# A change to a kernel

A Trainium2 kernel in raw Bass. Each change is traced through the code before it is run; then its result is given, and at the end why.

## The inputs

From the reference program:

~~~python
D_MODEL = 1024
BATCH = 1
SEQ = 512
DEPTH = 1
DEC_BATCH = 8
DEC_SEQ = 4
PAST_LEN = 4096
PAGE_SIZE = 128
ML_HEADS = 4
ML_DK = 128
ML_DV = 128
GLA_HEADS = 4
GLA_DK = 64
GLA_DV = 128
GLA_RANK = 16
GLA_TAU = 16.0
MIX_WIDTH = ML_HEADS * ML_DV + GLA_HEADS * GLA_DV
CHUNK = 64
N_MEM = 256
XA_HEADS = 4
XA_DH = D_MODEL // XA_HEADS
D_FF = 2816
EPS = 1e-6
IN_SIZES = (ML_HEADS * ML_DK, ML_HEADS * ML_DK, ML_HEADS * ML_DV, ML_HEADS, ML_HEADS, ML_HEADS * ML_DV,
            GLA_HEADS * GLA_DK, GLA_HEADS * GLA_DK, GLA_HEADS * GLA_DV, GLA_RANK, GLA_HEADS * GLA_DV)
D_IN = sum(IN_SIZES)
kernel_name = 'hymba_mlstm_gla_macaron_memxattn_step'
~~~

The reference program's inputs, by name, type and shape:

~~~text
x_prompt: float32 [1, 512, 1024]
x_sample: float32 [8, 4, 1024]
mem_prompt: float32 [1, 256, 1024]
cache_mem_k: float32 [1, 8, 256, 4, 256]
cache_mem_v: float32 [1, 8, 256, 4, 256]
state_mlstm_c: float32 [1, 8, 4, 128, 128]
state_mlstm_n: float32 [1, 8, 4, 128]
state_mlstm_m: float32 [1, 8, 4]
state_gla_s: float32 [1, 8, 4, 64, 128]
ffn1_norm_g: float32 [1, 1024]
ffn1_w_gate: float32 [1, 1024, 2816]
ffn1_w_up: float32 [1, 1024, 2816]
ffn1_w_down: float32 [1, 2816, 1024]
mix_norm_g: float32 [1, 1024]
w_in: float32 [1, 1024, 3608]
mlstm_b_i: float32 [1, 4]
mlstm_b_f: float32 [1, 4]
mlstm_out_g: float32 [1, 512]
gla_w_a2: float32 [1, 16, 256]
gla_b_a: float32 [1, 256]
gla_out_g: float32 [1, 512]
w_out: float32 [1, 1024, 1024]
xattn_norm_g: float32 [1, 1024]
mem_norm_g: float32 [1, 1024]
xattn_w_q: float32 [1, 1024, 1024]
xattn_w_k: float32 [1, 1024, 1024]
xattn_w_v: float32 [1, 1024, 1024]
xattn_w_o: float32 [1, 1024, 1024]
ffn2_norm_g: float32 [1, 1024]
ffn2_w_gate: float32 [1, 1024, 2816]
ffn2_w_up: float32 [1, 1024, 2816]
ffn2_w_down: float32 [1, 2816, 1024]
final_norm_g: float32 [1024]
~~~

## The kernel

This version passes the check below. Parts that the changes do not touch are left out, as marked.

~~~python
import concourse.bass as bass
from concourse import mybir
from contextlib import ExitStack
D = 1024
ND = D // 128
TP, B, TS = 512, 8, 4
NS = B * TS
T = TP + NS
HT = T // 2
FF = 2816
NF = FF // 128
H, DK, DV, GK = 4, 128, 128, 64
L = 128
NC = TP // L
MEM = 256
EPS = 1e-6
RANK = 16
LEVELS = 6
TAU = 16.0
Z_GA, Z_GATE, Z_GQ, Z_GK, Z_GV, Z_MQ, Z_MK, Z_MV, Z_MO, Z_GG, NZ = 0, 1, 2, 4, 6, 10, 14, 18, 22, 26, 30
# ... lines 21 to 26 left out
G_FFN1, G_MIX, G_XA, G_MEM, G_FFN2, G_FIN, G_ML, G_GLA, G_BA, N_GAIN = 0, 8, 16, 24, 32, 40, 48, 52, 56, 58
KV_RING = 5
LOG_EXP = "natural_log_exp_and_others"
UNIT = 1024
F32, F32R = mybir.dt.float32, mybir.dt.float32r
ALU, ACT, AX = mybir.AluOpType, mybir.ActivationFunctionType, mybir.AxisListType
def build(nc, a, o):
    ctx = ExitStack()
    with ctx:
        sems = {}
        def sem(name):
            if name not in sems:
                sems[name] = ctx.enter_context(nc.semaphore(name))
            return sems[name]
        base = (nc.sbuf_base + 63) // 64 * 64
        AT_X = base
        AT_XN = AT_X + ND * T * 4
        AT_H = AT_XN + 2 * ND * T * 4
        AT_W = AT_H + 2 * NF * T * 4
        AT_MISC = AT_W + 8 * UNIT * 4
        END = AT_MISC + 32000
        def at(name, shape, offset, dt=F32):
            size = 4
            for n in shape[1:]:
                size *= n
            assert offset + size <= END, name
            return nc.alloc_sbuf_tensor_at(name, shape, dt, offset=offset), (offset + size + 31) // 32 * 32
        x, _ = at("x", [128, ND, T], AT_X)
        xn_hi, p = at("xn_hi", [128, ND, T], AT_XN, F32R)
# ... lines 56 to 61 stand in the diff
            t_, p = at(f"raw{n}", [128, UNIT], p)
            raw.append(t_)
        for n in range(2):
            t_, p = at(f"w_hi{n}", [128, UNIT], p, F32R)
            w_hi.append(t_)
            t_, p = at(f"w_lo{n}", [128, UNIT], p, F32R)
# ... lines 68 to 71 left out
        gains, p = at("gains", [128, N_GAIN], p)
        rinv, p = at("rinv", [128, T], p)
        acc, p = at("acc", [128, T], p)
        sq, sig, hf = [], [], []
        AT_SQ = p
        for n in range(2):
            t_, p = at(f"sq{n}", [128, T], p)
            sq.append(t_)
            t_, p = at(f"sig{n}", [128, T], p)
            sig.append(t_)
            t_, p = at(f"hf{n}", [128, T], p)
# ... lines 83 to 100 left out
        for n in range(2):
            t_, p = at(f"kv_out{n}", [128, 2, 512], p)
            kv_out.append(t_)
        assert p <= AT_W
        z, p = at("z", [128, NZ, T], AT_H)
        rows, p = at("rows", [H, 8, T], p)
        R_U, R_W, R_B, R_M, R_WI, R_EM, R_WL, R_T = range(8)
# ... lines 108 to 124 stand in the diff
        kw_tok, p = at("kw_tok", [128, H, DK], p)
        gk_tok, p = at("gk_tok", [128, 2, 128], p)
        gv_tok, p = at("gv_tok", [128, H, DV], p)
        hinv = [at(f"hinv{n}", [128, 2, TP], p + n * 2 * TP * 4)[0] for n in range(2)]
        ew, p = at("ew", [128, H, L], p)
# ... lines 130 to 135 left out
        for n in range(H - 1):
            t_, p = at(f"ring{n}", [128, B, DV], p)
# ... lines 138 to 151 left out
        for n in range(2):
            t_, p = at(f"v_own{n}", [2 * NS, B, DV], p)
            v_own.append(t_)
        s_nrow, _ = at("s_nrow", [NS, DK], AT_H + NZ * T * 4 + 8 * T * 4)
        s_nrow2, _ = at("s_nrow2", [NS, DK], AT_H + NZ * T * 4 + 8 * T * 4 + 512)
        p2 = AT_H + NZ * T * 4 + 8 * T * 4 + 1024
        gk_pair, p2 = at("gk_pair", [2 * NS, 2, 128], p2)
        gv_pair, p2 = at("gv_pair", [2 * NS, 2, DV], p2)
        p2 = AT_H + Z_MK * T * 4
        q_pitch, s_pitch = NS + TS, 2 * NS + TS
# ... lines 162 to 167 stand in the diff
        p = AT_H
        xq, p = at("xq", [128, ND, T], p)
        kv = []
        for n in range(KV_RING):
            t_, p = at(f"kv{n}", [128, 2, D], p)
            kv.append(t_)
        kT = []
        for n in range(2):
            t_, p = at(f"kT{n}", [128, ND, MEM], p)
            kT.append(t_)
        prob, probT = [], []
        for n in range(2):
            t_, p = at(f"prob{n}", [128, H, MEM], p)
            prob.append(t_)
            t_, p = at(f"probT{n}", [128, ND, 128], p)
            probT.append(t_)
        q_pad, _ = at("q_pad", [128, ND, B, 32], AT_SQ)
        p_pad, _ = at("p_pad", [128, 2, H, B, NS], AT_H + (ND * T + KV_RING * 2 * D + 2 * ND * MEM + H * MEM) * 4)
        s_av = probT[1]
        xmx, p = at("xmx", [128, 3 * H], p)
        assert p <= AT_W
        yf, p = at("yf", [128, ND, T], AT_H)
        y_tok, p = at("y_tok", [128, NC + 1, D], p)
        assert p <= AT_W
        ps = ctx.enter_context(nc.psum_tensor("ps", [128, 8, 512], F32))
# ... lines 193 to 206 left out
        def level_mask(n):
            return const[:, C_LEVEL + 64 * n:C_LEVEL + 64 * n + 64]
# ... lines 209 to 214 left out
        def head(j):
            return z[:, Z_MQ + j, :] if j < H else z[:, Z_GV + j - H, :]
# ... lines 217 to 223 left out
        U_UP1, B_UP1 = 16, 5
        U_DN1, B_DN1 = U_UP1 + 2 * NF, B_UP1 + 2 * NF
        B_N2 = B_DN1 + ND
        U_IN, B_IN = U_DN1 + 3 * ND, B_N2 + 1
        U_OUT, B_OUT = U_IN + NZ, B_IN + NZ
        B_N3 = B_OUT + ND
        assert B_IN % 4 == 2
        U_XQ, B_XQ = U_OUT + ND, B_N3 + 1
        U_XO, B_XO = U_XQ + ND, B_XQ + ND
        B_N4 = B_XO + ND
        U_UP2, B_UP2 = U_XO + ND, B_N4 + 1
# ... lines 235 to 245 left out
        DN_K = [(0, 8), (8, 15), (15, 22)]
# ... lines 247 to 250 left out
        def _(sp):
            raw_ready = [sem(f"raw_ready{n}") for n in range(4)]
            lo_done = sem("lo_done")
# ... lines 254 to 256 left out
            def load(slot, src, free):
# ... lines 258 to 260 left out
                dst = raw[slot][:, 0:kts * cols].rearrange("p (k c) -> p k c", k=kts)
# ... lines 262 to 273 left out
            def load_down(n, u0):
                with sp.Fori(0, 2) as i:
                    for k in range(12):
                        lo, hi = DN_K[k % 3]
# ... lines 278 to 286 left out
            sp.wait_ge(lo_done, U_IN + 1 - 3)
# ... lines 288 to 290 left out
            sp.dma_start(gate_unit[:, :, 32:32 + H], w_in[:, :, COL_MF:COL_MF + H])\
              .then_inc(raw_ready[(U_IN + 1) % 4], 16)
# ... lines 293 to 301 left out
        def _(pool):
# ... lines 303 to 315 left out
            for n in range(4):
                pool.wait_ge(sem("evac"), (1, 2, 4, 5)[n])
                dst = (mem_k_out, mem_v_out)[n // 2][:, :, 512 * (n % 2):512 * (n % 2) + 512]
                pool.dma_start(dst, kv_out[n % 2][:, :, :]).then_inc(sem(f"kv_stored{n % 2}"), 16)
# ... lines 320 to 329 stand in the diff
            s_out = o["gla_s_s"][0].rearrange("b (p r) k v -> p (r k) b v", r=2)
            def load_state(n):
                src = c_in[n] if n < H else s_in[n - H]
                pool.dma_start(ring[n % H][:, :, :], src).then_inc(sem(f"state_in{n % H}"), 16)
            pool.wait_ge(sem("pe_unit"), U_IN + NZ)
# ... lines 335 to 368 left out
            for n in range(H + 2):
                pool.wait_ge(sem("upd_free"), n + 1)
                dst = c_out[n] if n < H else s_out[n - H]
# ... lines 372 to 381 left out
            for n in range(18):
                if n == 0:
                    pool.wait_ge(sem("ym_lo"), 8)
                    pool.wait_ge(sem("kv_stored0"), 32)
                    pool.wait_ge(sem("kv_stored1"), 32)
# ... lines 387 to 391 left out
                if n < 2:
                    src = (mem_k_out, mem_v_out)[n]
                else:
                    src = (a["cache_mem_k"], a["cache_mem_v"])[n // 10][0, (n - 2) % 8]\
                        .rearrange("(mb p) h d -> p mb (h d)", p=128)
                pool.dma_start(kv[n % KV_RING][:, :, :], src).then_inc(sem(f"kv_in{n % KV_RING}"), 16)
            for c in range(NC):
                pool.wait_ge(sem("y_copied"), c + 1)
                pool.dma_start(o["y_prompt"][0, c * L:(c + 1) * L, :], y_tok[:, c, :]).then_inc(sem("y_out"), 16)
# ... lines 401 to 404 left out
        def _(act):
            raw_ready = [sem(f"raw_ready{n}") for n in range(4)]
            pe_unit, evac = sem("pe_unit"), sem("evac")
# ... lines 408 to 412 left out
            def split(u0, i=0, per=0):
                act.wait_ge(raw_ready[u0 % 4], 16 * (u0 // 4 + 1) + i * (4 * per))
                if u0 >= 2:
                    act.wait_ge(pe_unit, i * per + (u0 - 1))
                act.activation(w_hi[u0 % 2][:, :], raw[u0 % 4][:, :], ACT.Copy).then_inc(sem("hi_done"), 1)
            def square(r, src, ready, value, i=0, per=0):
                act.wait_ge(ready, value)
                if r >= 2:
                    act.wait_ge(sem("acc_done"), i * per + (r - 1))
                act.activation(sq[r % 2][:, :], src, ACT.Square).then_inc(sem("sq_done"), 1)
            def norm_inverse(g, buf):
                act.preload_act_table_set(LOG_EXP)
                act.wait_ge(sem("norm_mm"), g + 1)
                act.activation(halves(sig[0][:, :]), pair(buf), ACT.Ln, bias=EPS, scale=1.0 / D).then_inc(evac, 1)
                act.wait_ge(evac, buf + 1)
# ... lines 428 to 439 stand in the diff
                       ("ffn2_norm_g", G_FFN2, 8), ("final_norm_g", G_FIN, 8),
                       ("mem_norm_g", G_MEM, 8), ("mlstm_out_g", G_ML, 4), ("gla_out_g", G_GLA, 4), ("gla_b_a", G_BA, 2)]
            for name, g, n in rows_of:
                src = a[name] if name == "final_norm_g" else a[name][0]
                act.dma_start(gain_rows[g:g + n, :], src.rearrange("(n p) -> n p", p=128))\
# ... lines 445 to 456 left out
            def kv_evac(n, buf, last_unit):
                act.wait_ge(pe_unit, last_unit + 1)
# ... lines 459 to 461 left out
                act.activation(kv_out[n % 2][:, 1, :], ps[:, 2 * (buf % 4) + 1, :], ACT.Copy,
                               scale=mem_r[:, 0, 1:2]).then_inc(evac, 1)
            for u in range(16):
# ... lines 465 to 475 left out
                if 1 <= u <= ND:
                    square(u - 1, x[:, u - 1, :], sem("x_made"), u)
                if u >= ND:
                    norm_hi(G_FFN1, u - ND, sem("gains_made"), 1)
            def ffn_up(n, u0, b0):
                act.preload_act_table(ACT.Sigmoid)
                with act.Fori(0, NF // 2) as i:
                    for k in range(4):
                        j = k // 2
                        if k % 2 == 0:
                            split(u0 + k + 2, i, 4)
                            act.wait_ge(evac, i * 4 + (b0 + k + 1))
                            act.activation(sig[j][:, :], sq[j][:, :], ACT.Sigmoid).then_inc(sem("sig_done"), 1)
# ... lines 489 to 509 stand in the diff
            ffn_down(U_DN1, B_DN1, 8, G_MIX)
            norm_inverse(1, B_N2)
            def level_exp(n):
                act.wait_ge(sem("lv_diff"), n)
                link(act.activation(lv_e[:, :, :], lv_e[:, :, :], ACT.Abs))
                act.activation(lv_e[:, :, :], lv_e[:, :, :], ACT.Exp, scale=-1.0 / TAU).then_inc(sem("lv_exp"), 1)
            for k in range(NZ):
                split(U_IN + k + 2)
                if k == S_DECAY:
# ... lines 519 to 521 left out
                    act.activation(lv_e[:, :, :], lv_e[:, :, :], ACT.Ln, bias=1.0).then_inc(sem("log_decay"), 1)
                if k in S_DIFF:
                    level_exp(S_DIFF.index(k) + 1)
                if k == S_SUM:
                    act.wait_ge(sem("lv_qk"), LEVELS + 1)
                    act.activation(lv_e[:, :, :], decay[:, :, :], ACT.Exp, scale=1.0 / TAU).then_inc(sem("in_exp"), 1)
                if k == S_IN:
                    act.wait_ge(sem("in_diff"), 1)
                    act.activation(lv_e[:, :, :], lv_e[:, :, :], ACT.Exp, scale=1.0 / TAU).then_inc(sem("in_exp"), 1)
# ... lines 531 to 540 left out
            act.wait_ge(evac, B_IN + NZ)
# ... lines 542 to 583 left out
            def head_squares(n):
                for j in (2 * n, 2 * n + 1):
                    if n:
                        act.wait_ge(sem("hn_mm"), j - 1)
                    act.activation(sq[j % 2][:, 0:TP], head(j)[:, 0:TP], ACT.Square).then_inc(sem("hn_sq"), 1)
            def head_inverse(n, mms, src, dst):
                act.wait_ge(sem("hn_mm"), mms)
                act.activation(dst, src, ACT.Ln, bias=EPS, scale=1.0 / DV).then_inc(sem("hn_root"), 1)
                act.wait_ge(sem("hn_root"), n + 1)
                act.activation(dst, dst, ACT.Exp, scale=-0.5).then_inc(sem("hn_inv"), 1)
# ... lines 594 to 601 left out
            act.activation(o_tok[:, :], ps[0:2 * NS, 1, 0:2 * DV], ACT.Copy).then_inc(sem("o_copied"), 1)
# ... lines 603 to 605 left out
            for n, zb in enumerate((Z_MQ, Z_GV)):
                ins = act.activation(heads_of(sq[0], n), z[:, zb:zb + H, TP:T], ACT.Square)
            ins.then_inc(sem("hn_sq"), 1)
            act.wait_ge(sem("hn_y"), 2 * H)
            head_inverse(H, 2 * H + 1, ps[:, 2, 0:2 * H * NS], sig[0][:, 0:2 * H * NS])
# ... lines 611 to 619 stand in the diff
            def exp_rows(n_mx, heads, scores, dst):
                for h in range(heads):
                    ins = act.activation(dst(h), scores(h), ACT.Exp, bias=xmx[:, h:h + 1], scale=1.0 / 16,
# ... lines 623 to 642 left out
            for b in range(B):
# ... lines 644 to 646 left out
                act.activation(kT[(b + 1) % 2][:, 0:4, :], k_banks(2 * b), ACT.Copy).then_inc(sem("kT_act"), 1)
            act.wait_ge(sem("x_max"), NC + 1)
            exp_rows(NC, 1, lambda h: ps[:, 4, 0:MEM], lambda h: prob[0][:, 0, :])
# ... lines 650 to 657 stand in the diff
            for c in range(NC + 1):
                n = L if c < NC else NS
                act.wait_ge(sem("yT_mm"), c + 1)
                q = 2 * (c % 4)
                act.activation(y_tok[0:n, c, :].rearrange("p (b f) -> p b f", b=2), ps[0:n, q:q + 2, :], ACT.Copy)\
                   .then_inc(sem("y_copied"), 1)
        @block.vector
        def _(dve):
            pe_unit, evac = sem("pe_unit"), sem("evac")
# ... lines 667 to 671 left out
            def split(u0, i=0, per=0):
                dve.wait_ge(sem("hi_done"), i * per + (u0 + 1))
                dve.tensor_tensor(w_lo[u0 % 2][:, :], raw[u0 % 4][:, :], w_hi[u0 % 2][:, :].bitcast(F32),
                                  ALU.subtract).then_inc(sem("lo_done"), 1)
            def add_square(r):
                dve.wait_ge(sem("sq_done"), r + 1)
                if r % ND == 0:
                    if r:
                        dve.wait_ge(sem("norm_inv"), r // ND)
                    dve.tensor_copy(acc[:, :], sq[r % 2][:, :]).then_inc(sem("acc_done"), 1)
                else:
# ... lines 683 to 696 stand in the diff
                dve.wait_ge(sem("memT_mm"), 2 * (d // 2) + 2)
                dve.tensor_scalar(mem_f[:, d, :], ps[:, d // 2, MEM * (d % 2):MEM * (d % 2) + MEM],
                                  gains[:, G_MEM + d:G_MEM + d + 1], None, ALU.mult).then_inc(sem("mem_f_done"), 1)
# ... lines 700 to 705 left out
            for u in range(16):
                split(u + 2)
                if u < ND:
# ... lines 709 to 711 left out
                    dve.tensor_copy(x[:, u, TP:T], ps[:, q + 1, 0:NS]).then_inc(sem("x_made"), 1)
                    if u >= 1:
                        add_square(u - 1)
                if u == ND:
                    add_square(u - 1)
                    dve.wait_ge(sem("gain_mm"), 2)
                    dve.tensor_copy(gains[:, :], ps[:, 5, 256:256 + N_GAIN]).then_inc(sem("gains_made"), 1)
# ... lines 719 to 721 left out
            dve.wait_ge(sem("norm_inv"), 1)
            def ffn_up(n, u0, b0):
                p0 = NF * n
                with dve.Fori(0, NF // 2) as i:
                    for k in range(4):
                        j = k // 2
                        if k % 2 == 0:
                            dve.wait_ge(pe_unit, i * 4 + (u0 + k + 1))
                            dve.tensor_tensor(halves(sq[j][:, :]), pair(b0 + k), halves(rinv[:, :]), ALU.mult)\
                               .then_inc(evac, 1)
                            split(u0 + k + 2, i, 4)
                        else:
# ... lines 734 to 740 left out
                            dve.wait_ge(pe_unit, i * 4 + (u0 + k + 1))
                            dve.tensor_tensor(halves(hf[j][:, :]), pair(b0 + k), halves(sig[j][:, :]), ALU.mult)\
                               .then_inc(evac, 1)
# ... lines 744 to 773 stand in the diff
            ffn_down(U_DN1, B_DN1, 8, 1, G_MIX)
            dve.wait_ge(sem("norm_inv"), 2)
            def row(r, lo=0, hi=T):
                return rows[:, r, lo:hi]
# ... lines 778 to 788 left out
            def level_diff(n):
                half = 1 << (n - 1)
                if n >= 2:
                    dve.wait_ge(sem("lv_qk"), n - 1)
                if half <= 16:
                    dst = lv_e[:, :, :].rearrange("p f t -> p (f t)").rearrange("p (b t) -> p b t", t=2 * half)
                    src = decay[:, :, :].rearrange("p f t -> p (f t)").rearrange("p (b t) -> p b t", t=2 * half)
                    dve.tensor_tensor(dst, src, src[:, :, half - 1:half].broadcast_to(list(src.shape)),
                                      ALU.subtract).then_inc(sem("lv_diff"), 1)
                else:
                    dst = lv_e[:, :, 0:TP].rearrange("p f (b t) -> p f b t", t=2 * half)
                    src = decay[:, :, 0:TP].rearrange("p f (b t) -> p f b t", t=2 * half)
                    dve.tensor_tensor(dst, src, src[:, :, :, half - 1:half].broadcast_to(list(src.shape)),
                                      ALU.subtract).then_inc(sem("lv_diff"), 1)
            def level_qk(n):
                if n >= 3:
                    dve.wait_ge(sem("lv_mm"), n - 1)
                dve.wait_ge(sem("lv_exp"), n)
# ... lines 807 to 832 stand in the diff
                    ins = dve.tensor_scalar(gla_a[0:64, :, r::2, 64:128],
                                            ps[0:64, 4 + 2 * (m % 2) + r, :].rearrange("p (c k t) -> p c k t", c=NC, k=2),
                                            GK ** -0.5, None, ALU.mult)
# ... lines 836 to 846 left out
            def into_chunk():
# ... lines 848 to 852 left out
                for n in range(2):
                    src = decay[:, n, 0:TP].rearrange("p (c t) -> p c t", c=NC)
                    dve.tensor_tensor(lv_e[:, n, 0:TP].rearrange("p (c t) -> p c t", c=NC),
                                      src[:, :, L - 1:L].broadcast_to([128, NC, L]), src, ALU.subtract)
                    src = decay[:, n, TP:T].rearrange("p (b t) -> p b t", b=B)
# ... lines 858 to 1057 left out
            for pr in range(2):
# ... lines 1059 to 1061 left out
                dve.wait_ge(sem(f"state_in{pr}"), 32)
                dve.wait_ge(sem("o_s"), pr + 1)
# ... lines 1064 to 1073 left out
            for j in range(2 * H):
                ins = gated(j, TP, T)
            link(ins)
            dve.wait_ge(sem("hn_inv"), H + 1)
            for n, zb in enumerate((Z_MQ, Z_GV)):
                ins = dve.tensor_tensor(z[:, zb:zb + H, TP:T], z[:, zb:zb + H, TP:T], heads_of(sig[0], n), ALU.mult)
# ... lines 1080 to 1097 stand in the diff
                   .then_inc(sem("x_max"), 1)
            def softmax_scale(k, pr, heads):
                dve.wait_ge(sem("x_exp"), k + 1)
# ... lines 1101 to 1143 left out
            for b in range(B):
                ins = dve.tensor_copy(p_pad[:, :, :, b, TS * b:TS * b + TS], p_rows[:, :, :, b, :])
            ins.then_inc(sem("pT_copied"), 1)
            dve.wait_ge(sem("sav_mm"), B)
            dve.tensor_copy(s_av[0:NS, :, :].rearrange("p (h e) f -> p h (e f)", h=H), ps[0:NS, 0:H, 0:256])\
               .then_inc(sem("sav_copied"), 1)
# ... lines 1150 to 1157 stand in the diff
            for d in range(ND):
                dve.scalar_tensor_tensor(out=yf[:, d, :], in0=x[:, d, :], scalar=gains[:, G_FIN + d:G_FIN + d + 1],
                                         in1=rinv[:, :], op0=ALU.mult, op1=ALU.mult).then_inc(sem("yf_done"), 1)
        @block.tensor
        def _(pe):
            pe_unit, evac, lo_done = sem("pe_unit"), sem("evac"), sem("lo_done")
            def mm(out, lhsT, rhs, start=True, stop=True):
                return pe.matmul(out, lhsT, rhs, start=start, stop=stop)
# ... lines 1166 to 1190 left out
            def norm(g, buf):
                pe.wait_ge(sem("acc_done"), 8 * (g + 1))
                if buf >= 4:
                    pe.wait_ge(evac, buf - 3)
                mm(pair(buf)[:, 0, :], ones, acc[:, 0:HT])
                mm(pair(buf)[:, 1, :], ones, acc[:, HT:T]).then_inc(sem("norm_mm"), 1)
            for u in range(16):
# ... lines 1198 to 1201 left out
                pe.wait_ge(lo_done, u + 1)
                if u < 4:
                    pe.wait_ge(sem("mem_lo_done"), 1 + u // 2)
                buf = (u // 4) % 2
                if u == 8:
                    pe.wait_ge(evac, 1)
                if u == 12:
                    pe.wait_ge(evac, 2)
                for kt in range(2):
                    k = 2 * (u % 4) + kt
                    cols = slice(512 * kt, 512 * kt + 512)
                    for mb in range(2):
                        dst, toks = ps[:, 2 * (buf % 4) + mb, :], slice(128 * mb, 128 * mb + 128)
# ... lines 1215 to 1217 left out
                ins.then_inc(pe_unit, 1)
                if u < ND:
                    transpose_x(u)
            def unit(u, buf, hi, lo, k0, nk, first, last, only=None, made=None, base_=0):
                for j in (range(nk) if only is None else (only,)):
                    wh = w_hi[u % 2][:, 128 * j:128 * j + 128]
                    wl = w_lo[u % 2][:, 128 * j:128 * j + 128]
                    for n, (w, m) in enumerate(((wh, hi), (wl, hi), (wh, lo))):
                        if made is not None and n in (0, 2):
                            pe.wait_ge(made[n // 2], base_ + j + 1)
                        for half in range(2):
                            ins = mm(ps[:, 2 * (buf % 4) + half, 0:HT], w, m[:, k0 + j, half * HT:(half + 1) * HT],
# ... lines 1230 to 1254 stand in the diff
                with pe.Fori(0, bodies) as i:
                    for k in range(4):
                        step(k, i)
            def ffn_down(n, u0, b0):
                with pe.Fori(0, 2) as i:
                    for k in range(12):
                        pe.wait_ge(lo_done, i * 12 + (u0 + k + 1))
                        if k % 3 == 0:
                            pe.wait_ge(evac, i * 4 + (b0 + k // 3 - 3))
# ... lines 1264 to 1273 stand in the diff
                for n in range(2):
                    for half in range(2):
                        ins = mm(ps[:, 4 + 2 * n + half, 0:HT], a2w[:, 128 * n:128 * n + 128],
                                 z[0:RANK, Z_GA, half * HT:(half + 1) * HT])
                ins.then_inc(sem("a2_mm"), 1)
            def level_scores(n):
                if n == 0:
                    q_, k_ = z[:, Z_GQ:Z_GQ + 2, :], z[:, Z_GK:Z_GK + 2, :]
# ... lines 1282 to 1305 stand in the diff
                        for r in range(2):
                            rr = slice(64 * r, 64 * r + 64)
                            for pr in range(2):
                                at_ = (m * 2 + pr) * NS
                                k_ = s_lv[rr, m - 1, 1, pr, :] if m else z[rr, Z_GK + pr, TP:T]
                                q_ = s_lv[rr, m - 1, 0, pr, :] if m else z[rr, Z_GQ + pr, TP:T]
                                ins = mm(ps[0:NS, 4 + r, at_:at_ + NS], k_, q_)
                ins.then_inc(sem("lv_mm"), 1)
            for k in range(2, NZ):
                pe.wait_ge(lo_done, U_IN + k + 1)
                pe.wait_ge(evac, B_IN + k - (3 if k < Z_GV else 1))
# ... lines 1317 to 1321 left out
            def chunk_first(c, n):
                t0 = c * L
                tt = slice(t0, t0 + n)
                if c == 0:
                    pe.wait_ge(sem("levels_done"), 1)
                    pe.wait_ge(sem("rows_exp"), 3)
                    pe.wait_ge(evac, B_IN + NZ)
# ... lines 1329 to 1359 left out
            for c in range(NC):
                chunk_first(c, L)
                tt = slice(c * L, c * L + L)
# ... lines 1363 to 1414 left out
            for h in range(H):
                pe.wait_ge(sem(f"state_in{h}"), 16)
                dst = ps[0:n, 0, h * DV:(h + 1) * DV]
# ... lines 1418 to 1434 left out
            def head_sum(n, dst, squares):
# ... lines 1436 to 1438 left out
                mm(dst, ones, squares).then_inc(sem("hn_mm"), 1)
            pe.wait_ge(sem("rows_filled"), 2)
            for pr in range(2):
                pe.wait_ge(sem(f"state_in{pr}"), 32)
# ... lines 1443 to 1450 left out
                for j in range(4 * pr, 4 * pr + 4):
                    head_sum(j, ps[:, 2 + j % 2, :], sq[j % 2][:, 0:TP])
            pe.wait_ge(sem("o_copied"), 1)
            for pr in range(2):
                ins = pe.transpose(ps[:, 1, 2 * n * pr:2 * n * (pr + 1)], o_tok[:, pr * DV:(pr + 1) * DV],
                                   const[0:2 * n, 0:2 * n])
# ... lines 1457 to 1464 stand in the diff
            pe.wait_ge(evac, B_XQ + ND)
            pe.wait_ge(sem("kv_in0"), 16)
            for k in range(ND):
                for mb in range(2):
                    col = MEM * (k % 2) + 128 * mb
# ... lines 1470 to 1501 left out
            def transpose_sample_k(b):
                buf = b + 2
# ... lines 1504 to 1530 left out
            for b in range(B):
                n = 10 + b
                pe.wait_ge(sem(f"kv_in{n % KV_RING}"), 16 * (n // KV_RING + 1))
                for h in range(H):
                    for mb in range(2):
                        ins = mm(ps[0:NS, h, 0:256], p_pad[:, mb, h, b, :], kv[n % KV_RING][:, mb, 256 * h:256 * h + 256],
                                 b == 0 and mb == 0, b == B - 1 and mb == 1)
                ins.then_inc(sem("sav_mm"), 1)
            pe.wait_ge(sem("sav_copied"), 1)
            for k in range(ND):
# ... lines 1541 to 1548 stand in the diff
            for c in range(NC + 1):
                n = L if c < NC else NS
# ... lines 1551 to 1567 left out
def _constants(np):
# ... lines 1569 to 1572 left out
    for n in range(LEVELS + 1):
        if n == 0:
            mask = s == t
        else:
            half = 1 << (n - 1)
            mask = (s // (2 * half) == t // (2 * half)) & (s % (2 * half) < half) & (t % (2 * half) >= half)
# ... lines 1579 to 1607 left out
~~~

## The check

Each version is built for the chip and then run in the instruction-level simulator with its race detector on. The run must end, and the outputs must be finite and agree with the reference within bounds. A version can fail by a data race, a semaphore race, a deadlock, NaN or inf, wrong values, a read of memory that it has not written, or a refusal by the build. The simulator fills memory that was never written with NaN and refuses most reads of bytes that still belong to an earlier tile. The race detector takes semaphore waits and drains, with what follows from them, as order. Queue order serves between TensorE's matmuls and transposes, except in the row-tile case below; on another engine it does not order a compute instruction's write after an earlier compute instruction's read, whatever the distance. It also counts as data races, when nothing orders them, two engines on one PSUM bank and 32-partition quadrant, reads included; two matmuls from different row tiles of one tiling mode into one bank and quadrant; and two Pool instructions in which different Q7 cores both read or both write the same 16 partitions, the cores being counted from each operand's start partition. A wait on an engine's compute instruction covers its earlier compute instructions. Most reads of SBUF or PSUM bytes last written under another tensor's name are refused, padding included.

## Change 1, to the kernel above

~~~diff
--- before.py
+++ after.py
@@ -56,6 +56,11 @@
         xn_lo, _ = at("xn_lo", [128, ND, T], p, F32R)
         h_hi, p = at("h_hi", [128, NF, T], AT_H, F32R)
         h_lo, _ = at("h_lo", [128, NF, T], p, F32R)
+        h2_hi, p = at("h2_hi", [128, NF, T], AT_XN, F32R)
+        h2_lo, p = at("h2_lo", [128, NF, T], p, F32R)
+        xn2_hi, p = at("xn2_hi", [128, ND, T], p, F32R)
+        xn2_lo, p = at("xn2_lo", [128, ND, T], p, F32R)
+        assert p <= AT_W
         raw, w_hi, w_lo = [], [], []
         p = AT_W
         for n in range(4):
@@ -108,17 +113,14 @@
         decay, p = at("decay", [128, 2, T], p)
         gla_a, p = at("gla_a", [128, NC, H, L], p)
         assert p <= AT_W
-        lv_q, lv_k = [], []
+        lv_qk = []
         p = AT_H + NZ * T * 4
         for n in range(2):
-            t_, p = at(f"lv_q{n}", [128, 2, T], p)
-            lv_q.append(t_)
-            t_, p = at(f"lv_k{n}", [128, 2, T], p)
-            lv_k.append(t_)
+            t_, p = at(f"lv_qk{n}", [128, 4, TP], p)
+            lv_qk.append(t_)
         assert p <= AT_H + NZ * T * 4 + 8 * T * 4
         lv_e, p = at("lv_e", [128, 2, T], AT_SQ)
         lv_acc, p = at("lv_acc", [128, NC, H, 64], p)
-        lv_tmp, p = at("lv_tmp", [128, NC, H, 64], p)
         assert p <= AT_SQ + 6 * T * 4
         p = AT_XN
         v_tok, p = at("v_tok", [128, H, DV], p)
@@ -162,6 +164,8 @@
         q_row, p2 = at("q_row", [128, H, B * q_pitch], p2)
         num_tok, p2 = at("num_tok", [NS, H * DV], p2)
         assert p2 <= AT_H + Z_MV * T * 4
+        y_hi, _ = at("y_hi", [128, 2 * H, T], AT_H + Z_MK * T * 4, F32R)
+        y_lo, _ = at("y_lo", [128, 2 * H, T], AT_H + NZ * T * 4, F32R)
         s_row, p2 = at("s_row", [128, 2, B * s_pitch + NS], AT_H + Z_MV * T * 4)
         o_tok, p2 = at("o_tok", [2 * NS, 2 * DV], p2)
         assert p2 <= AT_H + Z_MO * T * 4
@@ -320,10 +324,8 @@
             pool.wait_ge(sem("evac"), B_IN)
             pool.memset(gla_a[64:128, :, :, 0:64], 0.0).then_inc(sem("zeros_set"), 1)
             pool.wait_ge(sem("zeros_set"), 1)
-            for n in range(1, LEVELS):
-                pool.wait_ge(sem("lv_masked"), n + 1)
-                pool.tensor_tensor(lv_acc[:, :, :, :], lv_acc[:, :, :, :], lv_tmp[:, :, :, :], ALU.add)\
-                    .then_inc(sem("lv_added"), 1)
+            pool.wait_ge(sem("xnl_done"), 2 * ND)
+            pool.memset(lv_acc[:, :, :, :], 0.0).then_inc(sem("acc_zeroed"), 1)
             c_in = a["state_mlstm_c"][0].rearrange("b h k v -> h k b v")
             s_in = a["state_gla_s"][0].rearrange("b (p r) k v -> p (r k) b v", r=2)
             c_out = o["mlstm_c_s"][0].rearrange("b h k v -> h k b v")
@@ -428,12 +430,9 @@
                 act.activation(rinv[:, :], sig[0][:, :], ACT.Exp, scale=-0.5).then_inc(sem("norm_inv"), 1)
             def norm_hi(gain, d, ready, value):
                 act.wait_ge(ready, value)
-                act.activation(xn_hi[:, d, :], x[:, d, :], ACT.Copy, scale=gains[:, gain + d:gain + d + 1])\
+                dst = xn2_hi if gain == G_FFN2 else xn_hi
+                act.activation(dst[:, d, :], x[:, d, :], ACT.Copy, scale=gains[:, gain + d:gain + d + 1])\
                    .then_inc(sem("xnh_done"), 1)
-            def norm(g, gain, buf, units_done):
-                for d in range(ND):
-                    norm_hi(gain, d, pe_unit, units_done)
-                norm_inverse(g, buf)
             act.dma_start(mem_gain[:, :], a["mem_norm_g"][0].rearrange("(n p) -> n p", p=128))\
                .then_inc(sem("mem_gain_in"), 16)
             rows_of = [("ffn1_norm_g", G_FFN1, 8), ("mix_norm_g", G_MIX, 8), ("xattn_norm_g", G_XA, 8),
@@ -489,21 +488,27 @@
                         else:
                             split(u0 + k + 2, i, 4)
                             act.wait_ge(evac, i * 4 + (b0 + k + 1))
-                            act.activation(h_hi[:, bass.ds(i * 2 + j, 1), :].rearrange("p a t -> p (a t)"),
+                            act.activation((h_hi, h2_hi)[n][:, bass.ds(i * 2 + j, 1), :].rearrange("p a t -> p (a t)"),
                                            hf[j][:, :], ACT.Copy).then_inc(sem("hh_done"), 1)
+            def block_done(d, b0, r0, gain):
+                if gain is not None:
+                    norm_hi(gain, d, evac, b0 + d + 1)
+                square(r0 + d, x[:, d, :], evac, b0 + d + 1)
             def ffn_down(u0, b0, r0, gain):
                 for k in range(24):
+                    if k == 23 and gain is not None:
+                        split(u0 + k + 2)
                     if k % 3 == 2:
-                        d = k // 3
-                        square(r0 + d, x[:, d, :], evac, b0 + d + 1)
-                        if gain is not None:
-                            norm_hi(gain, d, evac, b0 + d + 1)
-                    if k < (24 if gain is not None else 22):
+                        block_done(k // 3, b0, r0, gain)
+                    if k < (23 if gain is not None else 22):
                         split(u0 + k + 2)
-            def residual(u0, b0, r0):
+            def residual(u0, b0, r0, gain):
                 for k in range(ND):
-                    square(r0 + k, x[:, k, :], evac, b0 + k + 1)
-                    split(u0 + k + 2)
+                    if k == ND - 1:
+                        split(u0 + k + 2)
+                    block_done(k, b0, r0, gain)
+                    if k < ND - 1:
+                        split(u0 + k + 2)
             act.wait_ge(sem("kv_stored0"), 32)
             act.wait_ge(sem("kv_stored1"), 32)
             ffn_up(0, U_UP1, B_UP1)
@@ -611,9 +616,9 @@
             act.wait_ge(sem("mixer_stored"), 1)
             act.wait_ge(sem("hn_y"), 2 * H + 1)
             for j in range(2 * H):
-                act.activation(xn_hi[:, j, :], head(j), ACT.Copy).then_inc(sem("ym_hi"), 1)
-            residual(U_OUT, B_OUT, 16)
-            norm(2, G_XA, B_N3, U_XQ)
+                act.activation(y_hi[:, j, :], head(j), ACT.Copy).then_inc(sem("ym_hi"), 1)
+            residual(U_OUT, B_OUT, 16, G_XA)
+            norm_inverse(2, B_N3)
             with act.Fori(0, 2) as i:
                 for k in range(4):
                     split(U_XQ + k + 2, i, 4)
@@ -650,8 +655,8 @@
             act.wait_ge(sem("savT_mm"), 1)
             act.activation(xn_hi[:, :, TP:T], ps[:, 5, 0:ND * NS].rearrange("p (k t) -> p k t", k=ND), ACT.Copy)\
                .then_inc(sem("av_hi"), 1)
-            residual(U_XO, B_XO, 24)
-            norm(3, G_FFN2, B_N4, U_UP2)
+            residual(U_XO, B_XO, 24, G_FFN2)
+            norm_inverse(3, B_N4)
             ffn_up(1, U_UP2, B_UP2)
             ffn_down(U_DN2, B_DN2, 32, None)
             norm_inverse(4, B_N5)
@@ -683,14 +688,11 @@
                     dve.wait_ge(sem("acc_done"), r)
                     dve.tensor_tensor(acc[:, :], acc[:, :], sq[r % 2][:, :], ALU.add).then_inc(sem("acc_done"), 1)
             def norm_lo(g, gain, d):
+                hi, lo = (xn2_hi, xn2_lo) if gain == G_FFN2 else (xn_hi, xn_lo)
                 dve.wait_ge(sem("xnh_done"), 8 * g + d + 1)
-                dve.scalar_tensor_tensor(out=xn_lo[:, d, :], in0=x[:, d, :], scalar=gains[:, gain + d:gain + d + 1],
-                                         in1=xn_hi[:, d, :].bitcast(F32), op0=ALU.mult, op1=ALU.subtract)\
+                dve.scalar_tensor_tensor(out=lo[:, d, :], in0=x[:, d, :], scalar=gains[:, gain + d:gain + d + 1],
+                                         in1=hi[:, d, :].bitcast(F32), op0=ALU.mult, op1=ALU.subtract)\
                    .then_inc(sem("xnl_done"), 1)
-            def norm(g, gain):
-                for d in range(ND):
-                    norm_lo(g, gain, d)
-                dve.wait_ge(sem("norm_inv"), g + 1)
             dve.wait_ge(sem("gain_mm"), 1)
             link(dve.tensor_copy(gains[:, G_MEM:G_MEM + 8], ps[:, 7, 0:8]))
             for d in range(ND):
@@ -744,30 +746,37 @@
                             split(u0 + k + 2, i, 4)
                             dve.wait_ge(sem("hh_done"), i * 2 + (p0 + j + 1))
                             fb = bass.ds(i * 2 + j, 1)
-                            dve.tensor_tensor(h_lo[:, fb, :].rearrange("p a t -> p (a t)"), hf[j][:, :],
-                                              h_hi[:, fb, :].bitcast(F32).rearrange("p a t -> p (a t)"),
+                            dve.tensor_tensor((h_lo, h2_lo)[n][:, fb, :].rearrange("p a t -> p (a t)"), hf[j][:, :],
+                                              (h_hi, h2_hi)[n][:, fb, :].bitcast(F32).rearrange("p a t -> p (a t)"),
                                               ALU.subtract).then_inc(sem("hl_done"), 1)
             def add_block(d, buf, scale):
                 dve.scalar_tensor_tensor(out=halves(x[:, d, :].rearrange("p a t -> p (a t)")), in0=pair(buf),
                                          scalar=scale, in1=halves(x[:, d, :].rearrange("p a t -> p (a t)")),
                                          op0=ALU.mult, op1=ALU.add).then_inc(evac, 1)
+            def block_lo(d, r0, g, gain):
+                if gain is not None:
+                    norm_lo(g, gain, d)
+                add_square(r0 + d)
             def ffn_down(u0, b0, r0, g, gain):
                 for k in range(24):
                     if k % 3 == 2:
                         d = k // 3
                         dve.wait_ge(pe_unit, u0 + k + 1)
                         add_block(slice(d, d + 1), b0 + d, 0.5)
-                        add_square(r0 + d)
-                        if gain is not None:
-                            norm_lo(g, gain, d)
-                    if k < (24 if gain is not None else 22):
+                        if k == 23 and gain is not None:
+                            split(u0 + k + 2)
+                        block_lo(d, r0, g, gain)
+                    if k < (23 if gain is not None else 22):
                         split(u0 + k + 2)
-            def residual(u0, b0, r0):
+            def residual(u0, b0, r0, g, gain):
                 for k in range(ND):
                     dve.wait_ge(pe_unit, u0 + k + 1)
                     add_block(slice(k, k + 1), b0 + k, 1.0)
-                    add_square(r0 + k)
-                    split(u0 + k + 2)
+                    if k == ND - 1:
+                        split(u0 + k + 2)
+                    block_lo(k, r0, g, gain)
+                    if k < ND - 1:
+                        split(u0 + k + 2)
             dve.wait_ge(sem("kv_stored0"), 32)
             dve.wait_ge(sem("kv_stored1"), 32)
             ffn_up(0, U_UP1, B_UP1)
@@ -807,26 +816,28 @@
                 if n <= 2:
                     dve.tensor_tensor(s_lv[:, n - 1, 0, :, :], z[:, Z_GQ:Z_GQ + 2, TP:T], lv_e[:, :, TP:T], ALU.mult)
                     dve.tensor_tensor(s_lv[:, n - 1, 1, :, :], z[:, Z_GK:Z_GK + 2, TP:T], lv_e[:, :, TP:T], ALU.mult)
-                dve.tensor_tensor(lv_q[n % 2][:, :, 0:TP], z[:, Z_GQ:Z_GQ + 2, 0:TP], lv_e[:, :, 0:TP], ALU.mult)
-                dve.tensor_tensor(lv_k[n % 2][:, :, 0:TP], z[:, Z_GK:Z_GK + 2, 0:TP], lv_e[:, :, 0:TP], ALU.mult)\
+                dve.tensor_tensor(lv_qk[n % 2][:, :, :].rearrange("p (a f) t -> p a f t", a=2),
+                                  z[:, Z_GQ:Z_GQ + 4, 0:TP].rearrange("p (a f) t -> p a f t", a=2),
+                                  lv_e[:, :, 0:TP].unsqueeze(1).broadcast_to([128, 2, 2, TP]), ALU.mult)\
                    .then_inc(sem("lv_qk"), 1)
             def level_masked(m):
                 dve.wait_ge(sem("lv_mm"), m + 1)
-                if m >= 2:
-                    dve.wait_ge(sem("lv_added"), m - 1)
-                for r in range(2):
-                    dst = (lv_acc if m == 0 else lv_tmp)[:, :, r::2, :]
-                    src = ps[:, 4 + 2 * (m % 2) + r, :].rearrange("p (c k t) -> p c k t", c=NC, k=2)
-                    mask = level_mask(m).unsqueeze(1).unsqueeze(1).broadcast_to([128, NC, 2, 64])
-                    ins = dve.tensor_tensor(dst, src, mask, ALU.mult)
-                ins.then_inc(sem("lv_masked"), 1)
+                if m == 0:
+                    dve.wait_ge(sem("acc_zeroed"), 1)
+                else:
+                    dve.wait_ge(sem("lv_masked"), m)
+                bank = 4 + 2 * (m % 2)
+                mask = level_mask(m).bitcast(mybir.dt.uint32).unsqueeze(1).unsqueeze(1)
+                dve.copy_predicated(lv_acc[:, :, :, :].rearrange("p c (k r) t -> p r (c k) t", r=2),
+                                    mask.broadcast_to([128, 2, 2 * NC, 64]),
+                                    ps[:, bank:bank + 2, :].rearrange("p r (q t) -> p r q t", t=64))\
+                   .then_inc(sem("lv_masked"), 1)
             def level_sum():
-                dve.wait_ge(sem("lv_added"), LEVELS - 1)
                 dve.wait_ge(sem("lv_masked"), LEVELS + 1)
                 dve.wait_ge(sem("zeros_set"), 1)
                 for lo in (0, 64):
-                    dve.tensor_tensor(gla_a[lo:lo + 64, :, :, lo:lo + 64], lv_acc[lo:lo + 64, :, :, :],
-                                      lv_tmp[lo:lo + 64, :, :, :], ALU.add)
+                    dve.tensor_scalar(gla_a[lo:lo + 64, :, :, lo:lo + 64], lv_acc[lo:lo + 64, :, :, :],
+                                      GK ** -0.5, None, ALU.mult)
                 dve.wait_ge(sem("lv_mm"), LEVELS + 2)
                 m = LEVELS + 1
                 for r in range(2):
@@ -1080,18 +1091,17 @@
             ins.then_inc(sem("hn_y"), 1)
             for j in range(2 * H):
                 dve.wait_ge(sem("ym_hi"), j + 1)
-                dve.tensor_tensor(xn_lo[:, j, :], head(j), xn_hi[:, j, :].bitcast(F32), ALU.subtract)\
+                dve.tensor_tensor(y_lo[:, j, :], head(j), y_hi[:, j, :].bitcast(F32), ALU.subtract)\
                    .then_inc(sem("ym_lo"), 1)
-            residual(U_OUT, B_OUT, 16)
-            norm(2, G_XA)
-            dve.wait_ge(sem("xnl_done"), 8 * 3)
-            dve.memset(q_pad[:, :, :, :], 0.0)
+            residual(U_OUT, B_OUT, 16, 2, G_XA)
+            dve.wait_ge(sem("norm_inv"), 3)
             with dve.Fori(0, 2) as i:
                 for k in range(4):
                     dve.wait_ge(pe_unit, i * 4 + (U_XQ + k + 1))
                     dve.tensor_tensor(halves(xq[:, bass.ds(i * 4 + k, 1), :].rearrange("p a t -> p (a t)")),
                                       pair(B_XQ + k), halves(rinv[:, :]), ALU.mult).then_inc(evac, 1)
                     split(U_XQ + k + 2, i, 4)
+            dve.memset(q_pad[:, :, :, :], 0.0)
             def softmax_max(scores, heads):
                 link(dve.tensor_reduce(xmx[:, 8:8 + heads], scores, AX.X, ALU.max))
                 dve.tensor_scalar(xmx[:, 0:heads], xmx[:, 8:8 + heads], -1.0 / 16, None, ALU.mult)\
@@ -1150,8 +1160,8 @@
             dve.wait_ge(sem("av_hi"), NC + 1)
             dve.tensor_tensor(xn_lo[:, :, TP:T], ps[:, 5, 0:ND * NS].rearrange("p (k t) -> p k t", k=ND),
                               xn_hi[:, :, TP:T].bitcast(F32), ALU.subtract).then_inc(sem("av_lo"), 1)
-            residual(U_XO, B_XO, 24)
-            norm(3, G_FFN2)
+            residual(U_XO, B_XO, 24, 3, G_FFN2)
+            dve.wait_ge(sem("norm_inv"), 4)
             ffn_up(1, U_UP2, B_UP2)
             ffn_down(U_DN2, B_DN2, 32, 4, None)
             dve.wait_ge(sem("norm_inv"), 5)
@@ -1230,25 +1240,28 @@
                                      first and j == 0 and n == 0, last and j == nk - 1 and n == 2)
                 if only is None or only == nk - 1:
                     ins.then_inc(pe_unit, 1)
-            LAG, NORM_AT = 2, 6
+            LAG, NORM_AT = 5, 6
             XN_MADE = (sem("xnh_done"), sem("xnl_done"))
-            def first_two(u0, b0, made, base_):
-                pe.wait_ge(lo_done, u0 + 2)
-                pe.wait_ge(evac, b0 - 2)
+            def first_two(u0, b0, hi, lo, made, base_):
+                pe.wait_ge(lo_done, u0 + 1)
+                pe.wait_ge(evac, b0 - 3)
                 for d in range(ND + LAG):
                     if d == NORM_AT and base_:
                         norm(base_ // 8, b0 - 1)
                     if d < ND:
-                        unit(u0, b0, xn_hi, xn_lo, 0, 8, True, True, d, made, base_)
+                        unit(u0, b0, hi, lo, 0, 8, True, True, d, made, base_)
+                    if d == LAG:
+                        pe.wait_ge(lo_done, u0 + 2)
+                        pe.wait_ge(evac, b0 - 2)
                     if d >= LAG:
-                        unit(u0 + 1, b0 + 1, xn_hi, xn_lo, 0, 8, True, True, d - LAG)
-            def blocks(u0, b0, bodies, made=None, base_=0):
+                        unit(u0 + 1, b0 + 1, hi, lo, 0, 8, True, True, d - LAG)
+            def blocks(u0, b0, bodies, hi, lo, made=None, base_=0):
                 def step(k, i=0):
                     pe.wait_ge(lo_done, i * 4 + (u0 + k + 1))
                     pe.wait_ge(evac, i * 4 + (b0 + k - 3))
-                    unit(u0 + k, b0 + k, xn_hi, xn_lo, 0, 8, True, True)
+                    unit(u0 + k, b0 + k, hi, lo, 0, 8, True, True)
                 if made is not None:
-                    first_two(u0, b0, made, base_)
+                    first_two(u0, b0, hi, lo, made, base_)
                     for k in (2, 3):
                         step(k)
                     bodies, u0, b0 = bodies - 1, u0 + 4, b0 + 4
@@ -1264,10 +1277,10 @@
                         lo, hi = DN_K[k % 3]
                         if k < 3:
                             pe.wait_ge(sem("hl_done"), NF * n + hi)
-                        unit(u0 + k, b0 + k // 3, h_hi, h_lo, lo, hi - lo, k % 3 == 0, k % 3 == 2)
-            blocks(U_UP1, B_UP1, NF // 2, XN_MADE, 0)
+                        unit(u0 + k, b0 + k // 3, (h_hi, h2_hi)[n], (h_lo, h2_lo)[n], lo, hi - lo, k % 3 == 0, k % 3 == 2)
+            blocks(U_UP1, B_UP1, NF // 2, xn_hi, xn_lo, XN_MADE, 0)
             ffn_down(0, U_DN1, B_DN1)
-            first_two(U_IN, B_IN, XN_MADE, 8)
+            first_two(U_IN, B_IN, xn_hi, xn_lo, XN_MADE, 8)
             def decay_product():
                 pe.wait_ge(evac, B_IN + Z_GV)
                 pe.wait_ge(sem("small_in"), 16 * 6)
@@ -1282,24 +1295,24 @@
                     pe.wait_ge(evac, B_IN + Z_GV)
                     pe.wait_ge(sem("y_decay"), 1)
                 else:
-                    q_, k_ = lv_q[n % 2][:, :, :], lv_k[n % 2][:, :, :]
+                    q_, k_ = lv_qk[n % 2][:, 0:2, :], lv_qk[n % 2][:, 2:4, :]
                     pe.wait_ge(sem("lv_qk"), n)
                 if n >= 2:
                     pe.wait_ge(sem("lv_masked"), n - 1)
-                for r in range(2):
-                    rr = slice(64 * r, 64 * r + 64)
-                    bank = 4 + 2 * (n % 2) + r
-                    for c in range(NC):
-                        for pr in range(2):
-                            at_ = (c * 2 + pr) * 64
-                            if n <= LEVELS:
-                                for j in range(2):
-                                    tt = slice(c * L + 64 * j, c * L + 64 * j + 64)
+                for c in range(NC):
+                    for pr in range(2):
+                        at_ = (c * 2 + pr) * 64
+                        for j in range(2 if n <= LEVELS else 1):
+                            for r in range(2):
+                                rr = slice(64 * r, 64 * r + 64)
+                                bank = 4 + 2 * (n % 2) + r
+                                tt = slice(c * L + 64 * j, c * L + 64 * j + 64)
+                                if n <= LEVELS:
                                     ins = mm(ps[64 * j:64 * j + 64, bank, at_:at_ + 64], k_[rr, pr, tt],
                                              q_[rr, pr, tt])
-                            else:
-                                ins = mm(ps[0:64, bank, at_:at_ + 64], k_[rr, pr, c * L:c * L + 64],
-                                         q_[rr, pr, c * L + 64:c * L + 128])
+                                else:
+                                    ins = mm(ps[0:64, bank, at_:at_ + 64], k_[rr, pr, tt],
+                                             q_[rr, pr, c * L + 64:c * L + 128])
                 if n == LEVELS + 1:
                     pe.wait_ge(sem("lv_masked"), n)
                     for m in range(3):
@@ -1457,8 +1470,8 @@
             ins.then_inc(sem("o_back"), 1)
             head_sum(2 * H, ps[:, 2, 0:2 * H * NS], sq[0][:, 0:2 * H * NS])
             pe.wait_ge(sem("hn_root"), H + 1)
-            blocks(U_OUT, B_OUT, 2, (sem("ym_hi"), sem("ym_lo")), 0)
-            blocks(U_XQ, B_XQ, 2, XN_MADE, 16)
+            blocks(U_OUT, B_OUT, 2, y_hi, y_lo, (sem("ym_hi"), sem("ym_lo")), 0)
+            blocks(U_XQ, B_XQ, 2, xn_hi, xn_lo, XN_MADE, 16)
             def k_ready(n):
                 pe.wait_ge(sem("kT_act"), n)
                 pe.wait_ge(sem("kT_dve"), n)
@@ -1541,8 +1554,8 @@
                 ins = pe.transpose(ps[:, 5, NS * k:NS * k + NS], s_av[0:NS, k, :], const[0:NS, 0:NS])
             ins.then_inc(sem("savT_mm"), 1)
             pe.wait_ge(sem("av_lo"), NC + 1)
-            blocks(U_XO, B_XO, 2)
-            blocks(U_UP2, B_UP2, NF // 2, XN_MADE, 24)
+            blocks(U_XO, B_XO, 2, xn_hi, xn_lo)
+            blocks(U_UP2, B_UP2, NF // 2, xn2_hi, xn2_lo, XN_MADE, 24)
             ffn_down(1, U_DN2, B_DN2)
             norm(4, B_N5)
             pe.wait_ge(evac, B_N5 + 1)
~~~

### Trace

1. Hunks in order.
- Layout: h2_hi/h2_lo/xn2_hi/xn2_lo from `AT_XN`. lv_q/lv_k become lv_qk[2] of [128,4,TP]; lv_tmp goes. y_hi is placed at `AT_H + Z_MK*T*4`, y_lo at `AT_H + NZ*T*4`.
- Pool: the lv_added loop goes. A memset of lv_acc comes in, with acc_zeroed.
- ACT: norm_hi picks xn2_hi for G_FFN2. ffn_up(1) writes h2_hi. block_done puts norm_hi before square, and the last split moves earlier. ym_hi now writes y_hi, and residual takes a gain.
- DVE: the same for the low halves. One wide lv_qk multiply, copy_predicated into lv_acc, scale in level_sum, y_lo, and the q_pad memset moves behind the XQ loop.
- PE: LAG 2 to 5, hi/lo passed as arguments, level_scores reordered, U_OUT reads y_hi/y_lo.

2. Layout sum. T = 544, so one row is 2176 bytes. h2_hi = h2_lo = 22*2176 = 47872, and xn2_hi = xn2_lo = 8*2176 = 17408. The total is 130560. `AT_W - AT_XN` = 34816 + 95744 = 130560. The assert `p <= AT_W` holds exactly.

3. Are xn2 writes safe beside attention data? Relative to AT_H, xn2_hi is 60928..78336 and xn2_lo is 78336..95744. They cover kT, prob, probT, xmx and p_pad. The first write is norm_hi on `evac >= B_XO + 1`, which follows `dve.wait_ge(pe_unit, u0 + k + 1)` for unit U_XO. The PE issues that unit after the savT transposes, and a wait covers the earlier PE instructions. ACT's last xmx reads precede its xnh_done, on which DVE waits before xn2_lo. h2_hi/h2_lo end at AT_H+60928, just below xn2_hi, and their first writes follow unit U_UP2, after all xn_hi reads of U_XO. Closed.

4. LAG = 5: can the PE starve? For U_IN, d = 0..4 needs xnh/xnl of blocks 0..4. At d = 5, `pe.wait_ge(lo_done, u0 + 2)` needs split(U_IN+1), which is split(U_DN1+25). ACT issues it at k = 23 before block_done, waiting pe_unit >= U_DN1+24, which the finished ffn_down gives. DVE issues it after add_block(7) and before norm_lo(7). At d = 6, norm waits acc_done 16, from `add_square(r0 + 7)`, which follows norm_lo(7); neither needs more from the PE. Buffers: b0 needs evac b0-3, b0+1 needs b0-2, the norm buffer b0-1 needs b0-4. Residual has split(u0+9) at k = 7 in the same manner. No cycle.

5. Pool memset of lv_acc. lv_acc lies at AT_SQ+4352..8448, over hf0 (4352..6528) and sq1 (6528..8704). xnl_done reaches 16 at norm_lo(7), but add_square(15) now comes after it and reads sq1. Is that a race? Pool has already passed `pool.wait_ge(sem("evac"), B_IN)`. B_IN = B_N2+1, so that count includes ACT's Ln of buffer B_N2, which waits norm_mm 2 and so acc_done 16. add_square(15) is done by then. The evac wait closes it, not the xnl_done wait. DVE's first lv_acc access waits acc_zeroed.

6. Level arithmetic. The masks are `s == t` and disjoint low/high half pairs for n = 1..6, so predicated copies fill the s <= t triangle once and the memset leaves zeros elsewhere. level_sum applies `GK ** -0.5`, matching the scale on level LEVELS+1. Shapes: lv_acc strides c = 256, k = 128 merge to 8 groups, giving [128,2,8,64]. The PSUM side is [128,2,8,64], and the mask is broadcast likewise. One tensor input is in PSUM and the others in SBUF at partition 0. The mask is a 4-byte bitcast where any nonzero is true. lv_masked chains the seven copies.

7. lv_qk: z rows 2..5 are GQ,GQ,GK,GK, matching slices 0:2 and 2:4. Two buffers take 16384 <= 17408 bytes. Rewriting buffer n%2 waits `lv_mm >= n-1`, so level n-2 is finished. In level_scores r selects both row tile and bank 4+2*(n%2)+r, so two row tiles never share a bank. Closed.

8. q_pad memset moved. It covers sq0, sig0, hf0 and sq1. norm_inv 3 follows the Exp that reads sig0 and all of acc_done, and DVE waited for it before the loop. Closed for the earlier readers; the later copy into q_pad is in omitted lines.

9. y_hi and y_lo as writes. y_hi spans rows 14..21 of z, AT_H+30464..47872. The head rows are 6..13, so the source is intact. y_lo is AT_H+65280..82688, over rows. mixer_stored and hn_y 2H+1 stand before the first write. The old mixer readers shown on PE and DVE are behind these.

10. Who else writes y_hi's bytes while U_OUT reads them? The kv ring starts at AT_H+17408, 8192 bytes per slot:
- kv0 17408..25600
- kv1 25600..33792
- kv2 33792..41984
- kv3 41984..50176
- kv4 50176..58368

y_hi at 30464..47872 is cut by kv1, kv2 and kv3. The Pool loader opens with `if n == 0: pool.wait_ge(sem("ym_lo"), 8)` plus the kv_stored waits. Before the change that was enough: once ym_lo is 8, z was copied to xn_hi/xn_lo and dead. Now the live operand itself is in that range.

11. Run by hand. DVE's eighth y_lo write gives ym_lo = 8. Pool issues kv0, which touches rows 8..11 only, harmless. For n = 1, `pool.dma_start(kv[n % KV_RING][:, :, :], src)` writes 25600..33792, which includes y_hi[:, 0, :] and part of y_hi[:, 1, :]. n = 2 takes 33792..41984. The PE at d = 7 of first_two has only just been released for n = 2 of j = 7 by the same ym_lo 8. Units U_OUT+1 (j = 3..7), U_OUT+2 .. U_OUT+7 (all j) still read y_hi. Nothing in the printed loader waits on pe_unit or on any PE semaphore before these loads.

12. Could something close it indirectly? The kv_stored waits concern kv_out stores from the prologue. ym_lo comes from DVE and orders the y_hi writes and DVE's y_hi reads, not the PE reads. Even the PE read of y_hi j = 0 in unit U_OUT is not ordered before the kv1 write. Lines 387 to 391 are left out and unchanged. They could hold ring-reuse waits, but the old layout gave slots 1..3 no reason to wait for U_OUT. The printed lines leave the access unordered. The kv1 write meets y_hi reads already made, so the unordered pair appears before a later PE read would find foreign bytes.

13. y_lo against the ring: 65280 is above 58368, so only kT and prob overlap it, and those come after XQ. xq at 0..17408 misses y_hi.

14. Weighing: layout size, lag, pool memset and predicated copy all close. The remaining fault is y_hi inside kv1..kv3 with the loader gated only by ym_lo 8. It does not depend on schedule unless an omitted line waits for the PE. The forecast is a data race between the kv loads and the U_OUT matmuls; the foreign-name read or wrong values would be a later consequence.

Verdict before the run: it fails with a data race (chance of passing: 14 in 100).

### Result

The version failed with a data race.

~~~text
PsumBankConflict: PSUM bank conflict (core 0): Activation READ(ps) and the earlier PE WRITE(ps) both use PSUM bank 2, partitions 0-31, and nothing orders them: the earlier instruction is PE instruction #257 and engine Activation is only synchronized with PE instructions through #252.
Prior Instruction I-3495 :  PE Matmult wait:S[xnl_done]>=1 out=[dt.float32@ps_set+1024:[[4096, 128], [1, 272]]] in=[dt.float32r@xn_lo_51_set:[[4352, 128], [1, 272]], dt.float32r@w_hi0_62_set:[[1024, 128], [1, 128]]] start_tensor_calc=False stop_tensor_calc=False tile_size=(128, 128) tile_position=(0, 0) 
Current Instruction I-972 : ACT Activation wait:S[kv_stored1]>=16 out=[dt.float32@kv_out1_93_set:[[1024, 128], [1, 512]]] in=[dt.float32@ps_set+1024:[[4096, 128], [1, 512]], 0, dt.float32@mem_r_77_set:[[4, 128], [1, 1]], 0] func=ActivationFunctionType.Copy 
~~~

## Trying a fix

ACT's read is the copy of `ps` bank 2 into `kv_out1`, behind `kv_stored1 >= 16`: the fourth prologue group, units 12 to 15, on `buf` 1. PE #257 is the `xn_lo` matmul of unit `U_UP1`. `B_UP1` is 5 and 5 % 4 is 1, so it writes bank 2 too. The Pool's `(1, 2, 4, 5)[n]` puts that evacuation at evac 5, while the new `b0 - 3` asks for 2. The old wait asked only for 3, so the old `lo_done` wait for `u0 + 2` likely carried the order; moving it behind `LAG` exposed the copy. A repair must count the fifth evacuation. Where `base_` is 0 no norm is pending and `b0` is attainable, so that wait is direct. Step 11's kv loads over `y_hi` have the same slip: `ym_lo` does not cover the PE reads, so they need `pe_unit`.

~~~diff
--- before.py
+++ after.py
@@ -392,4 +392,6 @@
                                    else ("sav_mm", was - 9))
                     pool.wait_ge(sem(name), value)
+                if n == 1:
+                    pool.wait_ge(sem("pe_unit"), U_OUT + ND)
                 if n < 2:
                     src = (mem_k_out, mem_v_out)[n]
@@ -1245,5 +1247,5 @@
             def first_two(u0, b0, hi, lo, made, base_):
                 pe.wait_ge(lo_done, u0 + 1)
-                pe.wait_ge(evac, b0 - 3)
+                pe.wait_ge(evac, b0 - 3 if base_ else b0)
                 for d in range(ND + LAG):
                     if d == NORM_AT and base_:
~~~

Evac 5 comes from the five prologue evacuations alone, none of which needs a `U_UP1` matmul, so the bank is free and no cycle forms. For `U_OUT` the count `B_OUT` was already awaited by the mixer. The Pool wait needs only the `U_OUT` units, whose weights come from SP, and kv1 to kv3 then land after the last `y_hi` read. Left-out mixer lines and the predicated copy could still hide a fault, but the printed orders close. Chance of passing: 77 in 100.

The patched version passed the check.

The patched version passes, so the second hunk gives bank 2 the order that the message found missing. The loosened `evac` waits of `U_IN`, `U_XQ` and `U_UP2` stay; that of `U_OUT` becomes `b0`, and the later `lo_done` wait stays in every call. The try says that a repair must count the fifth evacuation, but any wait ordered after that copy would serve: the kernel before the change passed without counting it. The first hunk guesses that left-out lines 387 to 391 hold no PE wait for n = 1 to 3. Its context shows that they do hold a wait which can name `sav_mm`, a PE semaphore; the condition on it is not printed. No run tested it alone, and its fault never showed. It gives up the overlap of the kv loads from kv1 on with the `U_OUT` units. The patched version was not run on a chip.

## Why change 1 failed

The deciding rule is the check's: two engines on one PSUM bank and 32-partition quadrant need an order, whatever they do there. The Trainium skill's PSUM page states the same collision on the chip. Before the change, the later `lo_done` count likely needed an ACT split that stood behind the evacuation in ACT's queue; the call of that evacuation is left out. A chip would be harmed too: a matmul could also overwrite the K/V product before it is copied out (not run).

The trace in hindsight. The outcome was forecast from a wrong cause: the trace blamed the kv ring over y_hi. Step 4 decided it wrongly. It ran only U_IN and residual, and its "b0 needs evac b0-3" was never tried with the numbers of `U_UP1`. Step 13's "only kT and prob overlap it" is false: y_lo ends at AT_H+82688, while probT0 and p_pad both start at AT_H+78848. Step 14's "all close" is false for the lag, whose moved waits opened the race, and its "The remaining fault is y_hi" omits the reported race. Step 11's "j = 3..7" is one short: with `LAG = 5`, the PE at `d == 7` still has j = 2..7 of unit U_OUT+1 to read. Steps 11 and 12 rest partly on left-out Pool lines. Neither run settles their fault: the first reported the prologue race, and the patched version has a wait that removes it if it was there. Step 5's argument for the lv_acc memset stands, since the patched version keeps those waits and passes.

To carry over. When a helper shared by several calls has its opening waits loosened, put each call's real buffer and semaphore numbers in, the first call included, and find the last use of the same PSUM bank and quadrant by another engine, and what ordered it before.
